# A change to a kernel

A Trainium2 kernel in raw Bass. Each change is traced through the code before it is run; then its result is given, and at the end why.

## The inputs

From the reference program:

~~~python
D_MODEL = 1024
BATCH = 1
SEQ = 2048
DEPTH = 2
CHUNK = 64
D_MIX = D_MODEL
HEAD_DIM = 64
ATT_WIDTH = D_MIX // 2
ATT_HEADS = ATT_WIDTH // HEAD_DIM
ATT_KV_HEADS = ATT_HEADS // 4
ATT_GROUP = ATT_HEADS // ATT_KV_HEADS
KV_WIDTH = ATT_KV_HEADS * HEAD_DIM
WINDOW = 128
WINDOW_CHUNKS = WINDOW // CHUNK
POOL_WIDTH = D_MIX // 4
POOL_WINDOWS = (2, 4, 8, 16)
POOL_GROUPS = len(POOL_WINDOWS)
POOL_GROUP_DIM = POOL_WIDTH // POOL_GROUPS
RET_WIDTH = D_MIX // 4
RET_HEADS = RET_WIDTH // HEAD_DIM
ROPE_BASE = 10000.0
IN_SIZES = (ATT_WIDTH, KV_WIDTH, KV_WIDTH, POOL_WIDTH, RET_WIDTH, RET_WIDTH, RET_WIDTH, RET_WIDTH)
D_IN = sum(IN_SIZES)
IN_SPLITS = [int(s) for s in np.cumsum(IN_SIZES)[:-1]]
N_EXPERTS = 32
N_EXPERT_GROUPS = 8
EXPERTS_PER_GROUP = N_EXPERTS // N_EXPERT_GROUPS
TOP_K = 2
D_EXPERT = D_MODEL // 2
EPS = 1e-6
kernel_name = "hybrid_swa_pool_retention_grouped_moe"
_drawn_inputs = setup_inputs
def setup_inputs(seed: int = 0) -> dict:
    key = jax.random.key(seed)
    ks = jax.random.split(key, 16)
    f32 = jnp.float32
    n = lambda k, shape, sc: jax.random.normal(k, shape, f32) * sc
    return {
        "x": n(ks[0], (BATCH, SEQ, D_MODEL), 1.0),
        "norm_mix": 1.0 + n(ks[1], (DEPTH, D_MODEL), 0.1),
        "w_in": n(ks[2], (DEPTH, D_MODEL, D_IN), D_MODEL ** -0.5),
        "q_norm": 1.0 + n(ks[3], (DEPTH, HEAD_DIM), 0.1),
        "k_norm": 1.0 + n(ks[4], (DEPTH, HEAD_DIM), 0.1),
        "sinks": n(ks[5], (DEPTH, ATT_HEADS), 0.5),
        "pool_w": n(ks[6], (DEPTH, POOL_GROUPS, POOL_GROUP_DIM, POOL_GROUP_DIM), POOL_GROUP_DIM ** -0.5),
        "pool_scale": 1.0 + n(ks[7], (DEPTH, POOL_WIDTH), 0.1),
        "w_out": n(ks[8], (DEPTH, D_MIX, D_MODEL), 0.5 * D_MIX ** -0.5),
        "norm_ffn": 1.0 + n(ks[9], (DEPTH, D_MODEL), 0.1),
        "router_w": n(ks[10], (D_MODEL, N_EXPERTS), D_MODEL ** -0.5),
        "router_b": n(ks[11], (N_EXPERTS,), 0.01),
        "w_gate": n(ks[12], (DEPTH, N_EXPERTS, D_MODEL, D_EXPERT), D_MODEL ** -0.5),
        "w_up": n(ks[13], (DEPTH, N_EXPERTS, D_MODEL, D_EXPERT), D_MODEL ** -0.5),
        "w_down": n(ks[14], (DEPTH, N_EXPERTS, D_EXPERT, D_MODEL), 0.5 * D_EXPERT ** -0.5),
    }
def setup_inputs(seed=0):
    import zlib
    import numpy as np
    out = dict(_drawn_inputs(seed))
    spreads = {}
    factors = {'sinks': 6.636}
    for name, (base, spread) in spreads.items():
        noise = np.random.default_rng([zlib.crc32(name.encode()), seed]).standard_normal(out[name].shape)
        drawn = base * np.exp(spread * noise) if base else spread * noise
        out[name] = __import__('jax').numpy.asarray(drawn.astype(out[name].dtype))
    for name, factor in factors.items():
        out[name] = (out[name] * factor).astype(out[name].dtype)
    return out
~~~

## The kernel

This version passes the check below. Parts that the changes do not touch are left out, as marked.

~~~python
from contextlib import ExitStack
import numpy as np
import concourse.bass as bass
from concourse import mybir
P = 128
SEQ, D, DEPTH = 2048, 1024, 2
TILES = SEQ // P
DC = D // P
DIN = 2048
HD = 64
QW, KVW, UW, RW = 512, 128, 256, 256
Q0, K0, V0 = 0, QW, QW + KVW
U0 = V0 + KVW
RQ0 = U0 + UW
RV0, RG0 = RQ0 + 2 * RW, RQ0 + 3 * RW
NE, DE = 32, 512
FC = DE // P
NT = 168
WIDTHS = (NT,) * 6 + (160,) * 2 + (152,) * 2 + (148,) * 3 + (140,) * 3 + (136,) * 8 + (P,) * 8
BLOCKS = tuple(1 + (w > P) for w in WIDTHS)
TURN_BLOCKS = sum(BLOCKS)
LANE_BLOCKS = tuple(sum(BLOCKS[b::2]) for b in range(2))
ROUNDS = -(-SEQ // NT)
STRIDE = ROUNDS * NT
PADS = 256
EPS = 1e-6
BIG = 1e30
FIRST = 4096
ARENA = 25024
WINDOWS = (2, 4, 8, 16)
# ... lines 31 to 33 left out
ALU = mybir.AluOpType
ACT = mybir.ActivationFunctionType
X = mybir.AxisListType.X
CONSTS = {}
# ... lines 38 to 44 left out
NCONST = _at
def constant_arrays():
    c = np.zeros((P, NCONST), np.float64)
    def put(name, a):
        at, n = CONSTS[name]
        c[:, at:at + n] = np.asarray(a, np.float64).reshape(P, n)
# ... lines 51 to 69 left out
    put("rev8", np.tile(8 - np.arange(8), (P, 1)))
    put("rev32", np.tile(32 - np.arange(32), (P, 1)))
    put("slot0", np.tile(STRIDE * np.arange(NE), (P, 1)))
    put("thr", np.tile(np.arange(ROUNDS), (P, 1)))
    put("keys", np.tile(32 - np.arange(32) + FIRST * 32 * (np.arange(32) == 0), (P, 1)))
    put("place32", np.tile(np.arange(32), (P, 1)))
    put("per_width", np.tile(1.0 / np.array(WIDTHS), (P, 1)))
    put("offset", np.tile((1.015 + FIRST * (np.arange(32) == 0)) / np.array(WIDTHS), (P, 1)))
# ... lines 78 to 88 left out
    both = lambda a: np.concatenate([a, a], 1)[:, :, None]
# ... lines 90 to 101 left out
def program(nc, x, small, w_in, w_out, w_gate, w_up, w_down, consts_d, rot_d, pads_d, out):
    hrows = nc.dram_tensor("hrows", (SEQ + PADS, D), F32).ap()
    table = nc.dram_tensor("table", (NE * STRIDE, 2), I32).ap()
    with ExitStack() as ctx:
        def sb(name, cols, dt=F32):
            return ctx.enter_context(nc.sbuf_tensor(name, [P, cols], dt))
        def sem(name):
            return ctx.enter_context(nc.semaphore(name))
        bank = [ctx.enter_context(nc.psum_tensor(f"bank{i}", [P, 512], F32)) for i in range(8)]
        bA, bB, bC, bD, bE, bF, bIP0, bIP1 = bank
        bIP = [bIP0, bIP1]
        cst = sb("cst", NCONST)
        def const(name, p0=0, p1=P):
            at, n = CONSTS[name]
            return cst[p0:p1, at:at + n]
        ident, before, ones, causal = (const(n) for n in ("ident", "before", "ones", "causal"))
# ... lines 118 to 132 left out
        base = sb("base", 32)
# ... lines 134 to 148 left out
        def part(phase, n):
            at = used[phase]
            used[phase] = at + n
            assert used[phase] <= ARENA, used
            return arena[:, at:at + n]
# ... lines 154 to 174 left out
        yc = part("mix", 256)
# ... lines 176 to 179 left out
        r32, oh1, oh2, pick, slots, junk = (part("mix", 32) for _ in range(6))
# ... lines 181 to 202 left out
        pe_ykv, kvd_read, ysq_ready, z_ready = sem("pe_ykv"), sem("kvd_read"), sem("ysq_ready"), sem("z_ready")
        exp_gate, silu_ready, yc_ready = sem("exp_gate"), sem("silu_ready"), sem("yc_ready")
        pe_pT, pT_ready, pe_lin, pool_ready = sem("pe_pT"), sem("pT_ready"), sem("pe_lin"), sem("pool_ready")
        pe_ycT, ycT_ready, pe_pv, attn_ready = sem("pe_ycT"), sem("ycT_ready"), sem("pe_pv"), sem("attn_ready")
        vw_ready = sem("vw_ready")
        pe_oproj, x_new = sem("pe_oproj"), sem("x_new")
        sumsq_2, h2n_ready = sem("sumsq_2"), sem("h2n_ready")
        exp_router, picks_ready, pe_rank = sem("exp_router"), sem("picks_ready"), sem("pe_rank")
        rank_read = sem("rank_read")
# ... lines 212 to 222 left out
        def gu_at(f, k, w):
            n = 2 * f + k
            return (bC, bD, bE)[n // 3][:, (n % 3) * w:(n % 3) * w + w]
        def at_width(tile, w):
            n = tile.shape[1] // NT
            return tile[:, 0:n * w].rearrange("p (n w) -> p n w", w=w)
        def blocks_to(i):
            return sum(BLOCKS[:i])
        def lane_blocks_to(i):
            return sum(BLOCKS[i % 2:i + 1:2])
        def wait_alone(e, s, value):
            e.wait_ge(s, value)
            e.sem_inc(passed, 1)
        def steps(e, run):
            run(0, 0, True, False, False)
            run(1, 1, True, True, False)
            with e.Fori(0, (TILES - 4) // 2) as i:
                run(i * 2 + 2, 0, True, True, True)
                run(i * 2 + 3, 1, True, True, True)
            run(TILES - 2, 0, True, True, True)
            run(TILES - 1, 1, True, True, True)
            run(TILES, 0, False, True, True)
            run(TILES + 1, 1, False, False, True)
        def has_next(s):
            return not isinstance(s, int) or s < TILES - 1
        def experts(run):
            for i in range(NE):
                run(i, i // 2, i % 2, WIDTHS[i])
        def half_count(l, s, b):
            if isinstance(s, int):
                return l * (TILES // 2 * 16) + (s // 2 + 1) * 16
            return l * (TILES // 2 * 16) + s * 8 + (16 if b == 0 else 8)
        def read_rounds(e, l):
            wait_alone(e, rounds_ready, l + 1)
            return e.value_load(rounds[0:1, 0:1], min_val=1, max_val=ROUNDS)
        def rows(t):
            return bass.ds(t * P, P)
        @block.sync
        def _(e):
# ... lines 262 to 266 left out
            with e.Fori(0, DEPTH) as l:
                h0 = e.snap(halves)
                def load_x(dst, full, t):
                    with e.If(l == 0):
                        e.dma_start(dst, x[rows(t), :]).then_inc(full, 16)
                    with e.Else():
                        e.dma_start(dst, out[rows(t), :]).then_inc(full, 16)
                def load_par():
                    e.dma_start(par[:, :], small[bass.ds(l, 1)].rearrange("o p n -> p (o n)")).then_inc(par_full, 16)
# ... lines 276 to 287 left out
                def rest():
                    e.dma_start(win[:, 3], w_in[bass.ds(l, 1), :, 1536:2048].rearrange(
                        "o (d p) c -> p (o d) c", p=P)).then_inc(win_full[3], 16)
                    e.dma_start(wout[:, :, :], w_out[bass.ds(l, 1)].rearrange(
                        "o (d p) c -> p (o d) c", p=P)).then_inc(wout_full, 16)
                    with e.If(l == 0):
                        wait_alone(e, x_adds, 1)
                        for k in range(PADS // P):
                            e.dma_start(hrows[SEQ + k * P:SEQ + (k + 1) * P, :], h2n).then_inc(pad_rows, 16)
                            e.dma_start(out[SEQ + k * P:SEQ + (k + 1) * P, :], h2n).then_inc(pad_rows, 16)
                    e.dma_start(table.rearrange("(p n) k -> p (n k)", p=P),
                                pads_d.rearrange("(p n) k -> p (n k)", p=P)).then_inc(table_clear, 16)
                def step(s, b, front, back, tail):
                    t0 = l * TILES + s
                    if tail:
# ... lines 303 to 323 left out
                def load_weights(i, b, n=None):
                    for g in range(2):
                        for k, w in enumerate((w_gate, w_up)):
                            src = w[bass.ds(l, 1), bass.ds(i, 1), g * 512:(g + 1) * 512, :]
                            e.dma_start(wexp[:, b, g, k * 2048:(k + 1) * 2048].rearrange("p (d f) -> p d f", d=4),
                                        src.rearrange("o u (d p) f -> p (o u d) f", p=P)).then_inc(w_full[g][b], 16)
                    if n is not None:
                        wait_alone(e, down_done, n + 1)
                    for k in range(2):
                        src = w_down[bass.ds(l, 1), bass.ds(i, 1), k * 256:(k + 1) * 256, :]
                        e.dma_start(wexp[:, b, 2, k * 2048:(k + 1) * 2048].rearrange("p (f c) -> p f c", f=2),
                                    src.rearrange("o u (f p) c -> p (o u f) c", p=P)).then_inc(w_full[2][b], 16)
                steps(e, step)
                R = read_rounds(e, l)
# ... lines 338 to 366 left out
        def _(e):
# ... lines 368 to 377 left out
            with e.Fori(0, DEPTH) as l:
                def step(s, b, front, back, tail):
                    t0 = l * TILES + s
                    o = 1 - b
                    if back:
                        wait_alone(e, silu_ready, t0)
                        wait_alone(e, z_ready, t0)
                        e.tensor_tensor(yc.rearrange("p (j a e) -> p a j e", j=2, a=2), z,
                                        sg.rearrange("p (j a e) -> p a j e", j=2, a=2), ALU.mult).then_inc(yc_ready, 1)
                    if tail:
                        wait_alone(e, slots_ready, t0 - 1)
# ... lines 389 to 422 left out
                R = read_rounds(e, l)
# ... lines 424 to 429 left out
                    def gather(i, b, w):
                        wait_alone(e, tab_full[b], (turn * LANE_BLOCKS[b] + lane_blocks_to(i)) * 16)
                        e.tensor_copy(rows_in[b][:, 0:1], tab0[:, 2 * i:2 * i + 1])
                        if w > P:
                            e.tensor_copy(rows_in[b][0:w - P, 1:2], tab1[0:w - P, 2 * i:2 * i + 1])
                        e.drain()
                        e.indirect_dma_start(xg[:, 0, :], None, hrows, bass.IndirectOffsetOnAxis(
                            ap=rows_in[b][:, 0:1].bitcast(U32), axis=0)).then_inc(gathered, 16)
                        if w > P:
                            e.indirect_dma_start(xg[0:w - P, 1, :], None, hrows, bass.IndirectOffsetOnAxis(
                                ap=rows_in[b][0:w - P, 1:2].bitcast(U32), axis=0)).then_inc(gathered, 16)
                    def targets(i, b, w):
                        e.tensor_copy(cur[b][:, 0:2], tab0[:, 2 * i:2 * i + 2])
                        if w > P:
                            e.tensor_copy(cur[b][0:w - P, 2:4], tab1[0:w - P, 2 * i:2 * i + 2])
# ... lines 445 to 457 left out
                    def expert(i, half, b, w):
                        if i >= 1:
                            wait_alone(e, pe_xT, (h * 2 + i) * 4)
                        gather(i, b, w)
                        if i < 2:
                            targets(i, b, w)
                        if i == 1:
                            e.drain().then_inc(targets_ready, 1)
                        if i >= 2:
                            add(i - 2, b, WIDTHS[i - 2])
# ... lines 468 to 473 left out
        def _(e):
# ... lines 475 to 479 left out
            with e.Fori(0, DEPTH) as l:
                e.wait_ge(par_full, (l + 1) * 16)
                def sumsq_front(s, b):
                    e.wait_ge(xf_full[b], half_count(l, s, b))
                    a(squares, xf[b], ACT.Square, accum_out=stat[:, 0:1]).then_inc(sumsq_f, 1)
                sumsq_front(0, 0)
                def step(s, b, front, back, tail):
                    t0 = l * TILES + s
                    o = 1 - b
# ... lines 489 to 497 left out
                    if front:
# ... lines 499 to 502 left out
                        a(proj[b][:, 0:512], bIP0[:, :], ACT.Copy).then_inc(proj_ready, 1)
                    if back:
                        e.wait_ge(neg_max, t0)
                        for k in range(2):
# ... lines 507 to 510 left out
                        a(stat[:, 40:48], stat[:, 32:40], ACT.Exp).then_inc(exp_done, 1)
                    if front:
                        e.wait_ge(proj_psum, t0 * 4 + 2)
                        a(proj[b][:, 512:1024], bIP1[:, :], ACT.Copy).then_inc(proj_ready, 1)
                    if tail:
                        e.wait_ge(pe_router, t0 - 1)
                        a(es, bA[:, 0:32], ACT.Exp, scale=-1.0).then_inc(exp_router, 1)
                    if back:
                        e.wait_ge(pe_ykv, t0)
                        for k in range(2):
                            a(ysq[:, k], (bE, bF)[k][:, 256:384].rearrange("p (h e) -> p h e", h=2), ACT.Square)
                        e.drain().then_inc(ysq_ready, 1)
                    if front:
                        e.wait_ge(proj_psum, t0 * 4 + 3)
                        a(proj[b][:, 1024:1536], bIP0[:, :], ACT.Copy).then_inc(proj_ready, 1)
                    if back:
                        e.wait_ge(pe_pT, t0)
                        for k in range(2):
# ... lines 529 to 533 left out
                        e.drain().then_inc(pool_ready, 1)
                    if front:
                        e.wait_ge(proj_psum, t0 * 4 + 4)
                        a(proj[b][:, 1536:2048], bIP1[:, :], ACT.Copy).then_inc(proj_ready, 1)
                    if back:
                        e.wait_ge(pe_pv, t0)
                        a(mixT[:, 0:4].rearrange("p j n -> p (j n)"), bF[:, :], ACT.Copy).then_inc(attn_ready, 1)
# ... lines 541 to 543 left out
                R = read_rounds(e, l)
                with e.Fori(0, R):
                    h = e.snap(halves)
                    def y_out(n, b, w):
                        e.wait_ge(x_adds, n)
                        for k in range(2 if w == P else 4):
                            e.wait_ge(pe_y, (n - 1) * 4 + (2 * k + 2 if w == P else k + 1))
                            m = P if k < 2 else w - P
                            a(ysb[0:m, k // 2, (k % 2) * 512:(k % 2) * 512 + 512], (bA, bB)[k % 2][0:m, :],
                              ACT.Copy, scale=cur[b][0:m, 1 + 2 * (k // 2):2 + 2 * (k // 2)].bitcast(F32)).then_inc(
                                  y_read, 2 if w == P else 1)
                    def expert(i, half, b, w):
# ... lines 556 to 566 left out
                        e.wait_ge(down_done, n + 3)
                        for k, bk in enumerate((bF, bIP0, bIP1)):
                            m = 3 if k < 2 else 2
                            a(yTs[:, 3 * k:3 * k + m].rearrange("p d n -> p (d n)"), bk[:, 0:m * w], ACT.Copy)
# ... lines 571 to 576 left out
        def _(e):
            v = nc.vector
            e.nop().then_inc(rank_read, 1)
            e.nop().then_inc(slots_free, 2)
            e.nop().then_inc(gu_done, 4)
# ... lines 582 to 585 left out
            def rstd(dst, src, n):
                w = dst.shape[1]
                val, y, t = newton[:, 0:w], newton[:, 16:16 + w], newton[:, 32:32 + w]
                v.tensor_scalar(val, src, 1.0 / n, EPS, ALU.mult, ALU.add)
                e.drain()
                v.tensor_scalar(t.bitcast(I32), val.bitcast(I32), 1, None, ALU.logical_shift_right)
                e.drain()
                v.tensor_scalar(y.bitcast(I32), t.bitcast(I32), -1.0, float(0x5f3759df), ALU.mult, ALU.add)
                e.drain()
                for k in range(3):
                    v.tensor_tensor(t, y, y, ALU.mult)
                    e.drain()
                    v.scalar_tensor_tensor(out=t, in0=t, scalar=-0.5, in1=val, op0=ALU.mult, op1=ALU.mult)
                    e.drain()
                    v.scalar_tensor_tensor(out=dst if k == 2 else y, in0=t, scalar=1.5, in1=y, op0=ALU.add, op1=ALU.mult)
                    e.drain()
            def bc(ap, shape):
                return ap.to_broadcast(shape)
            def norm_front(l, s):
                e.wait_ge(sumsq_f, l * TILES + s + 1)
                rstd(stat[:, 1:2], stat[:, 0:1], D)
            e.wait_ge(consts_full, 16)
            with e.Fori(0, DEPTH) as l:
                e.wait_ge(par_full, (l + 1) * 16)
                v.tensor_scalar(qgs[:, :], qg, HD ** -0.5, None, ALU.mult)
                v.tensor_copy(base[:, :], const("slot0"))
                v.memset(state[0], 0.0)
                e.drain()
                def hn_of(s, b):
                    norm_front(l, s)
                    v.tensor_scalar(hn, xf[b], stat[:, 1:2], None, ALU.mult).then_inc(hn_ready, 1)
                def hT_of(s):
                    e.wait_ge(pe_hnT, l * TILES + s + 1)
                    for k in range(2):
                        v.tensor_tensor(hT[:, 4 * k:4 * k + 4], (bA, bB)[k][:, :].rearrange("p (d n) -> p d n", d=4),
                                        bc(gmix[:, 4 * k:4 * k + 4].unsqueeze(2), [P, 4, P]), ALU.mult)
                    e.drain().then_inc(hT_ready, 1)
                e.wait_ge(x_adds, e.snap(halves) * 2 + 1)
                hn_of(0, 0)
                def step(s, b, front, back, tail):
                    t0 = l * TILES + s
                    o = 1 - b
                    if not (back or tail):
                        hT_of(s)
                    if back:
                        e.wait_ge(pe_qkrT, t0)
                        v.tensor_copy(rT.rearrange("p j n -> p (j n)"), bE[:, :]).then_inc(rT_ready, 1)
                    if back:
                        e.wait_ge(pe_scores, t0)
                        for k in range(2):
                            v.tensor_tensor(iT.rearrange("p (j a) n -> p a j n", a=2)[:, k],
                                            (bE, bF)[k][:, 0:256].rearrange("p (j n) -> p j n", j=2),
                                            bc(causal.unsqueeze(1), [P, 2, P]), ALU.mult)
                        e.drain().then_inc(inner_ready, 1)
                        if isinstance(s, int) and s == 1:
                            for k in range(2):
                                v.memset((bC, bD)[k][:, :].rearrange("p (g c n) -> p g c n", g=2, c=2)[:, :, 0, 64:128], -3e38)
# ... lines 643 to 651 left out
                        e.drain().then_inc(neg_max, 1)
                    if tail:
                        e.wait_ge(pe_h2T, t0 - 1)
                        for k in range(2):
                            v.tensor_tensor(h2T[:, 4 * k:4 * k + 4], (bA, bB)[k][:, :].rearrange("p (d n) -> p d n", d=4),
                                            bc(gffn[:, 4 * k:4 * k + 4].unsqueeze(2), [P, 4, P]), ALU.mult)
                        e.drain().then_inc(h2T_ready, 1)
                    if back:
                        e.wait_ge(exp_gate, t0)
                        v.tensor_scalar(eg, eg, 1.0, None, ALU.add)
                        e.drain()
                        v.reciprocal(eg, eg)
                        e.drain()
                        v.tensor_tensor(sg, eg, proj[o][:, RG0:RG0 + RW], ALU.mult).then_inc(silu_ready, 1)
                        e.wait_ge(exp_done, t0)
                        v.tensor_tensor(stat[:, 24:32], stat[:, 24:32], stat[:, 40:48], ALU.add)
                        e.drain()
                        v.reciprocal(stat[:, 24:32], stat[:, 24:32])
                        e.drain()
                        v.tensor_tensor(pr.rearrange("p a g n -> p (a g) n"), pr.rearrange("p a g n -> p (a g) n"),
                                        bc(stat[:, 24:32].unsqueeze(2), [P, 8, P]), ALU.mult).then_inc(probs_ready, 1)
                        e.wait_ge(pe_ykv, t0)
                        v.tensor_tensor(kv, bB[:, 0:128].rearrange("p (j e) -> p j e", j=2), state[o], ALU.add)
                        v.tensor_copy(dT, bB[:, 256:512].rearrange("p (j n) -> p j n", j=2))
                        e.drain().then_inc(kvd_read, 1)
                        v.tensor_tensor(state[b], kv, const("gamma").rearrange("p (j e) -> p j e", j=2), ALU.mult)
                        e.wait_ge(ysq_ready, t0)
                        v.tensor_reduce(stat[:, 48:52], ysq.rearrange("p a j e -> p (a j) e"), X, ALU.add)
                        e.drain()
                        rstd(stat[:, 48:52], stat[:, 48:52], HD)
                        for k in range(2):
                            v.tensor_tensor(z[:, k], (bE, bF)[k][:, 256:384].rearrange("p (h e) -> p h e", h=2),
                                            bc(stat[:, 48 + 2 * k:50 + 2 * k].unsqueeze(2), [P, 2, HD]), ALU.mult)
                        e.drain().then_inc(z_ready, 1)
                    if tail:
                        route(l, s, b)
                    if back:
                        e.wait_ge(pe_ycT, t0)
                        v.tensor_copy(mixT[:, 6:8].rearrange("p j n -> p (j n)"), bE[:, 0:256]).then_inc(ycT_ready, 1)
                    if front:
                        e.wait_ge(proj_ready, t0 * 4 + 2)
                        v.tensor_tensor(sq, proj[b][:, 0:640], proj[b][:, 0:640], ALU.mult)
                        e.drain()
                        v.tensor_reduce(stat[:, 52:62], sq.rearrange("p (h d) -> p h d", h=10), X, ALU.add)
                        e.drain()
                        rstd(stat[:, 52:62], stat[:, 52:62], HD)
                        v.tensor_tensor(qn.rearrange("p (h d) -> p h d", h=8), proj[b][:, 0:512].rearrange("p (h d) -> p h d", h=8),
                                        bc(stat[:, 52:60].unsqueeze(2), [P, 8, HD]), ALU.mult)
                        for k in range(2):
                            v.tensor_tensor(kn.rearrange("p (g k d) -> p g k d", g=2, k=2)[:, :, k],
                                            proj[b][:, 512:640].rearrange("p (h d) -> p h d", h=2),
                                            bc(stat[:, 60:62].unsqueeze(2), [P, 2, HD]), ALU.mult)
                        e.drain().then_inc(qk_ready, 1)
                    if tail:
                        place(l, s, b)
                    if front and has_next(s):
                        hn_of(s + 1, o)
                        if not back:
                            hT_of(s + 1)
                    if back:
                        for k in range(2):
                            e.wait_ge(pe_oproj, (t0 - 1) * 2 + k + 1)
                            if k == 0:
                                e.wait_ge(xr_full[o], half_count(l, s - 1, o))
                            cols = slice(512 * k, 512 * k + 512)
                            v.tensor_tensor(xr[o][:, cols], xr[o][:, cols], bIP[k][:, :], ALU.add).then_inc(x_new, 1)
                            if k == 0 and front and has_next(s):
                                hT_of(s + 1)
                        e.wait_ge(sumsq_2, t0)
                        rstd(stat[:, 5:6], stat[:, 4:5], D)
                        if isinstance(s, int) and s == 1:
                            e.wait_ge(pad_rows, PADS // P * 32)
                        else:
                            e.wait_ge(h_stored, (t0 - 1) * 16)
                        v.tensor_scalar(h2n, xr[o], stat[:, 5:6], None, ALU.mult).then_inc(h2n_ready, 1)
                def first_of(vals, width, top, hot, rev):
                    v.tensor_reduce(top, vals, X, ALU.max)
                    e.drain()
                    v.scalar_tensor_tensor(out=r32[:, 0:width], in0=vals, scalar=top, in1=rev, op0=ALU.is_equal, op1=ALU.mult)
                    e.drain()
                    v.tensor_reduce(top, r32[:, 0:width], X, ALU.max)
                    e.drain()
                    v.tensor_scalar(hot, rev, top, None, ALU.is_equal)
                    e.drain()
                def route(l, s, b):
                    e.wait_ge(exp_router, l * TILES + s - 1)
                    v.tensor_scalar(es, es, 1.0, None, ALU.add)
                    e.drain()
                    v.reciprocal(sc, es)
                    e.drain()
                    v.tensor_tensor(bi, sc, rb, ALU.add)
                    e.drain()
                    b4 = bi.rearrange("p (g k j) -> p g k j", g=8, k=2)
                    v.tensor_tensor(g2, b4[:, :, :, 0], b4[:, :, :, 1], ALU.max)
# ... lines 746 to 764 left out
                    first_of(mb2, 32, stat[:, 2:3], oh2, const("rev32"))
                    v.tensor_tensor(pick, oh1, oh2, ALU.add).then_inc(picks_ready, 1)
                    v.tensor_tensor_reduce(junk, oh1, sc, 1.0, 0.0, ALU.mult, ALU.add, stat[:, 6:7])
                    e.drain()
                    v.tensor_tensor_reduce(junk, oh2, sc, 1.0, 0.0, ALU.mult, ALU.add, stat[:, 7:8])
                    e.drain()
                    v.tensor_tensor(stat[:, 3:4], stat[:, 6:7], stat[:, 7:8], ALU.add)
                    e.drain()
                    v.reciprocal(stat[:, 3:4], stat[:, 3:4])
                    e.drain()
                def place(l, s, b):
                    t0 = l * TILES + s
                    e.wait_ge(slots_free, t0 - 1)
                    v.tensor_scalar(pay[b][:, :].bitcast(F32).rearrange("p (k c) -> p k c", k=2)[:, :, 1], stat[:, 6:8],
                                    stat[:, 3:4], None, ALU.mult)
                    v.tensor_copy(pay[b][:, :].rearrange("p (k c) -> p k c", k=2)[:, :, 0], tok[:, :])
                    e.drain()
                    v.tensor_scalar(tok[:, :], tok[:, :], float(P), None, ALU.add)
                    e.wait_ge(pe_rank, t0 - 1)
                    v.tensor_tensor(slots, bA[:, 32:64], base[:, :], ALU.add)
                    e.drain()
                    v.tensor_tensor(base[:, :], bA[:, 64:96], base[:, :], ALU.add)
                    v.tensor_tensor_reduce(junk, oh1, slots, 1.0, 0.0, ALU.mult, ALU.add, slotf[:, 0:1])
                    e.drain()
                    v.tensor_tensor_reduce(junk, oh2, slots, 1.0, 0.0, ALU.mult, ALU.add, slotf[:, 1:2])
                    e.drain().then_inc(rank_read, 1)
                    v.tensor_copy(sloti[b][:, :], slotf).then_inc(slots_ready, 1)
                v.tensor_copy(tok[:, :], bc(const("token"), [P, 2]))
                e.drain()
                steps(e, step)
                v.tensor_tensor(base[:, :], base[:, :], const("slot0"), ALU.subtract)
                e.drain()
                v.scalar_tensor_tensor(out=keys[:, :], in0=base[:, :], scalar=32.0, in1=const("keys"), op0=ALU.mult, op1=ALU.add)
                e.drain()
                v.tensor_tensor_reduce(junk, keys[:, :], ident[:, 0:32], 1.0, 0.0, ALU.mult, ALU.add, ranks[:, 0:1])
                e.drain()
                v.tensor_scalar(junk, keys[:, :], ranks[:, 0:1], None, ALU.is_gt)
                e.drain()
                v.tensor_reduce(ranks[:, 1:2], junk, X, ALU.add)
                e.drain()
                for k, what in enumerate((ranks[:, 0:1], const("token"))):
                    v.scalar_tensor_tensor(out=hot_keys[:, 32 * k:32 * k + 32], in0=const("place32"), scalar=ranks[:, 1:2],
                                           in1=bc(what, [P, 32]), op0=ALU.is_equal, op1=ALU.mult)
# ... lines 808 to 823 left out
                R = read_rounds(e, l)
                with e.Fori(0, R):
                    h = e.snap(halves)
                    def x_in(n, w):
                        xT = at_width(xT_all, w)
                        for k in range(4):
                            e.wait_ge(pe_xT, n * 4 + k + 1)
                            v.tensor_tensor(xT[:, 2 * k:2 * k + 2], (bA, bB)[k % 2][:, 0:2 * w].rearrange("p (d n) -> p d n", d=2),
                                            bc(gffn[:, 2 * k:2 * k + 2].unsqueeze(2), [P, 2, w]), ALU.mult).then_inc(xT_read, 1)
                    x_in(h * 2, WIDTHS[0])
                    def expert(i, half, b, w):
                        n = h * 2 + i
                        sgm, hTm = at_width(sgm_all, w), at_width(hTm_all, w)
                        e.wait_ge(silu_done, n * 3 + 1)
                        v.tensor_tensor(hTm[:, 0], sgm[:, 0], gu_at(0, 1, w), ALU.mult).then_inc(hid_ready, 1)
                        e.wait_ge(silu_done, n * 3 + 2)
                        v.tensor_tensor(hTm[:, 1:3], sgm[:, 1:3], bD[:, 0:3 * w].rearrange("p (k n) -> p k n", n=w)[:, 0::2],
                                        ALU.mult).then_inc(hid_ready, 1)
                        e.wait_ge(silu_done, n * 3 + 3)
                        v.tensor_tensor(hTm[:, 3], sgm[:, 3], gu_at(3, 1, w), ALU.mult).then_inc(hid_ready, 1)
                        if i < NE - 1:
                            x_in(n + 1, WIDTHS[i + 1])
# ... lines 846 to 848 left out
        def _(e):
# ... lines 850 to 852 left out
            e.reg_mov(turns, 0)
            mm = nc.tensor.matmul
            def tr(dst, src, m=P):
                return nc.tensor.transpose(dst, src, ident[0:m, 0:m])
            e.wait_ge(consts_full, 16)
            with e.Fori(0, DEPTH) as l:
                e.wait_ge(y_read, e.snap(halves) * 8 + 1)
                e.wait_ge(par_full, (l + 1) * 16)
                def step(s, b, front, back, tail):
                    t0 = l * TILES + s
                    o = 1 - b
                    first = isinstance(s, int) and s == 1
                    def chunk(n, part=(0, DC)):
                        if not front:
                            return
                        if part[0] == 0:
                            if n == 0:
                                e.wait_ge(hT_ready, t0 + 1)
                            e.wait_ge(win_full[n], (l + 1) * 16)
                            if n < 2 and tail:
                                e.wait_ge(x_new, (t0 - 2) * 2 + n + 1)
                            if n >= 2 or first:
                                e.wait_ge(proj_ready, t0 * 4 + n - 1)
                        for d in range(*part):
                            i = mm(bIP[n % 2][:, :], hT[:, d], win[:, n, d], start=(d == 0), stop=(d == DC - 1))
                        if part[1] == DC:
                            i.then_inc(proj_psum, 1)
                    def y_at(a, j):
                        return (bE, bF)[a][:, 256 + 64 * j:320 + 64 * j]
                    def hn_transposes(t):
                        e.wait_ge(hn_ready, l * TILES + t + 1)
                        for d in range(DC):
                            i = tr((bA, bB)[d // 4][:, (d % 4) * P:(d % 4) * P + P], hn[:, d * P:(d + 1) * P])
                        i.then_inc(pe_hnT, 1)
                    if not (back or tail):
                        hn_transposes(s)
                    if not front:
                        e.wait_ge(rank_read, t0 - 1)
                        e.wait_ge(pool_ready, t0 - 1)
                    if back:
                        if not first:
                            e.wait_ge(pT_ready, t0 - 1)
                            e.wait_ge(ycT_ready, t0 - 1)
                        e.wait_ge(qk_ready, t0)
                        for j in range(4):
                            tr(bC[:, j * P:(j + 1) * P], qn[:, j * P:(j + 1) * P])
                        for g in range(2):
                            tr(bD[:, g * P:(g + 1) * P], kn[:, g * P:(g + 1) * P])
                        e.wait_ge(rope_ready, t0)
                        for j in range(4):
                            i = tr(bE[:, j * P:(j + 1) * P], rk[:, j * P:(j + 1) * P])
                        i.then_inc(pe_qkrT, 1)
                    chunk(0)
                    if back:
                        e.wait_ge(qkT_ready, t0)
                        for g in range(2):
                            for c in range(2):
                                for a in range(2):
                                    ph = slice(64 * a, 64 * a + 64)
                                    q = qT[ph, g, c].rearrange("p j n -> p (j n)")
                                    at = (2 * g + c) * P
                                    dst = (bC, bD)[a]
# ... lines 915 to 917 left out
                                    else:
                                        keys = kTr[ph, g, :, o]
                                    mm(dst[:, at:at + P].rearrange("p (c n) -> p c n", c=2), q, keys, start=True, stop=True)
                        if not first:
                            e.wait_ge(attn_ready, t0 - 1)
                            e.wait_ge(z_ready, t0 - 1)
                        e.wait_ge(rT_ready, t0)
                        for j in range(2):
                            for a in range(2):
                                ph = slice(64 * a, 64 * a + 64)
                                mm((bE, bF)[a][:, j * P:(j + 1) * P], rT[ph, 2 + j], rT[ph, j], start=True, stop=True)
                        for j in range(2):
                            for a in range(2):
                                ph = slice(64 * a, 64 * a + 64)
                                i = mm(y_at(a, j), rT[ph, j], state[o][ph, j], start=False, stop=False, skip_group_check=True)
                        i.then_inc(pe_scores, 1)
                    if tail:
                        e.wait_ge(h2n_ready, t0 - 1)
                        for d in range(DC):
                            i = tr((bA, bB)[d // 4][:, (d % 4) * P:(d % 4) * P + P], h2n[:, d * P:(d + 1) * P])
                        i.then_inc(pe_h2T, 1)
                    chunk(1)
                    if tail:
                        e.wait_ge(h2T_ready, t0 - 1)
                        for d in range(DC):
                            i = mm(bA[:, 0:32], h2T[:, d], rw[:, d], start=(d == 0), stop=(d == DC - 1))
                        i.then_inc(pe_router, 1)
                    chunk(2, (0, 4))
                    if back:
                        u = proj[o][:, U0:U0 + UW]
                        rv = proj[o][:, RV0:RV0 + RW]
                        for h in range(4):
                            ph = slice(64 * (h % 2), 64 * (h % 2) + 64)
                            mm(bB[ph, 64 * (h // 2):64 * (h // 2) + 64], rk[:, 256 + 64 * h:320 + 64 * h],
                               rv[:, 64 * h:64 * h + 64], start=True, stop=True)
                        for j in range(2):
                            for last in ((False,) if first else (False, True)):
                                for g in (2 * j, 2 * j + 1):
                                    ph = slice(64 * (g % 2), 64 * (g % 2) + 64)
                                    dst = bB[ph, 256 + P * j:256 + P * j + P]
                                    cols = slice(64 * g, 64 * g + 64)
                                    if first:
                                        mm(dst, u[:, cols], pool_first[:, g], start=True, stop=True)
                                    elif not last:
                                        mm(dst, u[:, cols], pool_cur[:, g], start=True, stop=False)
                                    else:
                                        mm(dst, upv[b][:, cols], pool_prev[:, g], start=False, stop=True)
                        e.wait_ge(inner_ready, t0)
                        for a in range(2):
                            for j in range(2):
                                hh = 2 * j + a
                                i = mm(y_at(a, j), iT[:, hh], rv[:, 64 * hh:64 * hh + 64], start=False, stop=True, skip_group_check=True)
                        i.then_inc(pe_ykv, 1)
                    chunk(2, (4, DC))
                    if back:
                        e.wait_ge(probs_ready, t0)
                        for a in range(2):
                            for g in range(4):
                                i = tr((bC, bD)[a][:, g * P:(g + 1) * P], pr[:, a, g])
                        i.then_inc(pe_pT, 1)
                        wait_alone(e, kvd_read, t0)
                        for j in range(2):
                            i = mm(bB[:, P * j:P * j + P], pw[:, j], dT[:, j], start=True, stop=True)
                        i.then_inc(pe_lin, 1)
                        e.wait_ge(yc_ready, t0)
                        for j in range(2):
                            i = tr(bE[:, j * P:(j + 1) * P], yc[:, j * P:(j + 1) * P])
                        i.then_inc(pe_ycT, 1)
                    chunk(3, (0, 4))
                    if back:
                        e.wait_ge(pT_ready, t0)
                        e.wait_ge(vw_ready, t0)
                        for g in range(2):
                            for c in range(2):
                                for a in range(2):
                                    ph = slice(64 * a, 64 * a + 64)
                                    val = (v0w[o] if c == 0 else proj[o][:, V0:V0 + KVW])[:, 64 * g:64 * g + 64]
                                    dst = bF[ph, :].rearrange("p (j n) -> p j n", j=4)[:, 2 * g:2 * g + 2, 64 * c:64 * c + 64]
                                    i = mm(dst, val, prT[:, a, 2 * g + c], start=True, stop=True)
                        i.then_inc(pe_pv, 1)
                    if tail:
                        e.wait_ge(picks_ready, t0 - 1)
                        mm(bA[:, 32:64], before, pick, start=True, stop=True)
                        mm(bA[:, 64:96], ones, pick, start=True, stop=True).then_inc(pe_rank, 1)
                    chunk(3, (4, DC))
                    if back:
                        e.wait_ge(wout_full, (l + 1) * 16)
                        e.wait_ge(pool_ready, t0)
                        e.wait_ge(ycT_ready, t0)
                        for k in range(2):
                            if front:
                                e.wait_ge(proj_ready, t0 * 4 + 3 + k)
                            elif k == 0:
                                e.wait_ge(x_new, (t0 - 2) * 2 + 2)
                            for n, d in enumerate((4, 5, 6, 7, 0, 1, 2, 3)):
                                if n == 4 and k == 0:
                                    e.wait_ge(attn_ready, t0)
                                i = mm(bIP[k][:, :], mixT[:, d], wout[:, d, 512 * k:512 * k + 512], start=(n == 0), stop=(n == DC - 1))
                            i.then_inc(pe_oproj, 1)
                            if k == 0 and front and has_next(s):
                                if tail:
                                    e.wait_ge(rank_read, t0)
                                hn_transposes(s + 1)
                    elif front:
                        hn_transposes(s + 1)
                steps(e, step)
                e.wait_ge(keys_ready, l + 1)
                mm(bB[:, 0:64], ones, hot_keys[:, :], start=True, stop=True).then_inc(pe_order, 1)
                R = read_rounds(e, l)
                e.wait_ge(x_new, (l + 1) * TILES * 2)
                wait_alone(e, rank_read, (l + 1) * TILES + 1)
                with e.Fori(0, R):
                    h = e.snap(halves)
                    turn = e.snap(turns)
                    def x_in(i, n, w, ks=range(4)):
                        if ks[0] == 0:
                            e.wait_ge(gathered, (turn * TURN_BLOCKS + blocks_to(i + 1)) * 16)
                        for k in ks:
                            if k < 2 and i >= 2:
                                e.wait_ge(y_read, (n - 1) * 4 + k)
                            if k >= 2:
                                e.wait_ge(xT_read, n * 4 + k - 1)
                            for j in range(2):
                                d = 2 * k + j
                                at = (bA, bB)[k % 2][:, j * w:j * w + w]
                                last = tr(at[:, 0:P], xg[:, 0, d * P:(d + 1) * P])
                                if w > P:
                                    last = tr(at[:, P:w], xg[0:w - P, 1, d * P:(d + 1) * P], w - P)
                            last.then_inc(pe_xT, 1)
                    def y_out(n, w, ks=range(4)):
# ... lines 1048 to 1050 left out
                        for k in ks:
                            if k >= 2 and w == P:
                                continue
                            if k >= 2:
                                wait_alone(e, y_read, (n - 1) * 4 + k)
                            m0, m = (0, P) if k < 2 else (P, w - P)
                            for j in range(4):
                                d = 4 * (k % 2) + j
                                i = tr((bA, bB)[k % 2][0:m, j * P:(j + 1) * P], yTs[:, d, m0:m0 + m])
                            i.then_inc(pe_y, 2 if w == P else 1)
                    def hidden(b, f, k, d, w):
                        xT = at_width(xT_all, w)
                        lhs = wexp[:, b, d // 4, k * 2048 + d % 4 * 512 + f * P:k * 2048 + d % 4 * 512 + f * P + P]
                        start = d == 0 and k == 0 and f != 1
                        return mm(gu_at(f, k, w), lhs, xT[:, d, 0:w], start=start, stop=(d == DC - 1), skip_group_check=True)
                    e.wait_ge(y_read, h * 8 + 1)
                    x_in(0, h * 2, WIDTHS[0])
                    def expert(i, half, b, w):
# ... lines 1069 to 1072 left out
                        for d in range(4):
                            for k in range(2):
                                for f in range(FC):
                                    hidden(b, f, k, d, w)
                            if i > 0 and d >= 1:
                                y_out(n, WIDTHS[i - 1], ((0, 1), (2,), (3,))[d - 1])
                        wait_alone(e, w_full[1][b], (h + half + 1) * 32)
# ... lines 1080 to 1088 left out
                        for f in range(FC):
                            if f != 2:
                                wait_alone(e, hid_ready, n * 3 + (1, 2, 2, 3)[f])
                            for d in range(DC):
                                lhs = wexp[:, b, 2, f * D + d * P:f * D + d * P + P]
                                dst = (bF, bIP0, bIP1)[d // 3][:, (d % 3) * w:(d % 3) * w + w]
                                j = mm(dst, lhs, hTm[:, f, 0:w], start=(f == 0 and d % 3 == 0), stop=(f == FC - 1), skip_group_check=True)
                            if f < 2 and i < NE - 1:
                                x_in(i + 1, n + 1, WIDTHS[i + 1], (f + 2,))
                        j.then_inc(down_done, 1)
# ... lines 1099 to 1102 left out
_SMALL = ["norm_mix", "norm_ffn", "q_norm", "k_norm", "sinks", "pool_w", "pool_scale", "router_w", "router_b"]
def kernel(**inputs):
# ... lines 1105 to 1112 left out
    args = [nc.dram_tensor(name, a.shape, mybir.dt.from_np(a.dtype), kind="ExternalInput").ap()
            for name, a in arrays.items()]
    out = nc.dram_tensor("out", (SEQ + PADS, D), F32, kind="ExternalOutput").ap()
# ... lines 1116 to 1119 left out
~~~

## The check

Each version is built for the chip and then run in the instruction-level simulator with its race detector on. The run must end, and the outputs must be finite and agree with the reference within bounds. A version can fail by a data race, a semaphore race, a deadlock, NaN or inf, wrong values, a read of memory that it has not written, or a refusal by the build. The simulator fills memory that was never written with NaN and refuses most reads of bytes that still belong to an earlier tile. The race detector takes semaphore waits and drains, with what follows from them, as order. Queue order serves between TensorE's matmuls and transposes, except in the row-tile case below; on another engine it does not order a compute instruction's write after an earlier compute instruction's read, whatever the distance. It also counts as data races, when nothing orders them, two engines on one PSUM bank and 32-partition quadrant, reads included; two matmuls from different row tiles of one tiling mode into one bank and quadrant; and two Pool instructions in which different Q7 cores both read or both write the same 16 partitions, the cores being counted from each operand's start partition. A wait on an engine's compute instruction covers its earlier compute instructions. Most reads of SBUF or PSUM bytes last written under another tensor's name are refused, padding included.

## Change 1, to the kernel above

~~~diff
--- before.py
+++ after.py
@@ -670,6 +670,9 @@
                         e.drain()
                         v.tensor_tensor(pr.rearrange("p a g n -> p (a g) n"), pr.rearrange("p a g n -> p (a g) n"),
                                         bc(stat[:, 24:32].unsqueeze(2), [P, 8, P]), ALU.mult).then_inc(probs_ready, 1)
+                    if front and has_next(s):
+                        hn_of(s + 1, o)
+                    if back:
                         e.wait_ge(pe_ykv, t0)
                         v.tensor_tensor(kv, bB[:, 0:128].rearrange("p (j e) -> p j e", j=2), state[o], ALU.add)
                         v.tensor_copy(dT, bB[:, 256:512].rearrange("p (j n) -> p j n", j=2))
@@ -702,12 +705,8 @@
                                             proj[b][:, 512:640].rearrange("p (h d) -> p h d", h=2),
                                             bc(stat[:, 60:62].unsqueeze(2), [P, 2, HD]), ALU.mult)
                         e.drain().then_inc(qk_ready, 1)
-                    if tail:
-                        place(l, s, b)
-                    if front and has_next(s):
-                        hn_of(s + 1, o)
-                        if not back:
-                            hT_of(s + 1)
+                    if front and has_next(s) and not back:
+                        hT_of(s + 1)
                     if back:
                         for k in range(2):
                             e.wait_ge(pe_oproj, (t0 - 1) * 2 + k + 1)
@@ -717,6 +716,8 @@
                             v.tensor_tensor(xr[o][:, cols], xr[o][:, cols], bIP[k][:, :], ALU.add).then_inc(x_new, 1)
                             if k == 0 and front and has_next(s):
                                 hT_of(s + 1)
+                            if k == 0 and tail:
+                                place(l, s, b)
                         e.wait_ge(sumsq_2, t0)
                         rstd(stat[:, 5:6], stat[:, 4:5], D)
                         if isinstance(s, int) and s == 1:
@@ -724,6 +725,8 @@
                         else:
                             e.wait_ge(h_stored, (t0 - 1) * 16)
                         v.tensor_scalar(h2n, xr[o], stat[:, 5:6], None, ALU.mult).then_inc(h2n_ready, 1)
+                    elif tail:
+                        place(l, s, b)
                 def first_of(vals, width, top, hot, rev):
                     v.tensor_reduce(top, vals, X, ALU.max)
                     e.drain()
@@ -781,9 +784,9 @@
                     e.drain()
                     v.tensor_scalar(tok[:, :], tok[:, :], float(P), None, ALU.add)
                     e.wait_ge(pe_rank, t0 - 1)
-                    v.tensor_tensor(slots, bA[:, 32:64], base[:, :], ALU.add)
-                    e.drain()
-                    v.tensor_tensor(base[:, :], bA[:, 64:96], base[:, :], ALU.add)
+                    v.tensor_tensor(slots, bE[:, 384:416], base[:, :], ALU.add)
+                    e.drain()
+                    v.tensor_tensor(base[:, :], bE[:, 416:448], base[:, :], ALU.add)
                     v.tensor_tensor_reduce(junk, oh1, slots, 1.0, 0.0, ALU.mult, ALU.add, slotf[:, 0:1])
                     e.drain()
                     v.tensor_tensor_reduce(junk, oh2, slots, 1.0, 0.0, ALU.mult, ALU.add, slotf[:, 1:2])
@@ -884,6 +887,10 @@
                         for d in range(DC):
                             i = tr((bA, bB)[d // 4][:, (d % 4) * P:(d % 4) * P + P], hn[:, d * P:(d + 1) * P])
                         i.then_inc(pe_hnT, 1)
+                    def rank(t0):
+                        e.wait_ge(picks_ready, t0 - 1)
+                        mm(bE[:, 384:416], before, pick, start=True, stop=True)
+                        mm(bE[:, 416:448], ones, pick, start=True, stop=True).then_inc(pe_rank, 1)
                     if not (back or tail):
                         hn_transposes(s)
                     if not front:
@@ -893,6 +900,8 @@
                         if not first:
                             e.wait_ge(pT_ready, t0 - 1)
                             e.wait_ge(ycT_ready, t0 - 1)
+                        if tail:
+                            e.wait_ge(rank_read, t0 - 1)
                         e.wait_ge(qk_ready, t0)
                         for j in range(4):
                             tr(bC[:, j * P:(j + 1) * P], qn[:, j * P:(j + 1) * P])
@@ -979,10 +988,6 @@
                         for j in range(2):
                             i = mm(bB[:, P * j:P * j + P], pw[:, j], dT[:, j], start=True, stop=True)
                         i.then_inc(pe_lin, 1)
-                        e.wait_ge(yc_ready, t0)
-                        for j in range(2):
-                            i = tr(bE[:, j * P:(j + 1) * P], yc[:, j * P:(j + 1) * P])
-                        i.then_inc(pe_ycT, 1)
                     chunk(3, (0, 4))
                     if back:
                         e.wait_ge(pT_ready, t0)
@@ -995,28 +1000,31 @@
                                     dst = bF[ph, :].rearrange("p (j n) -> p j n", j=4)[:, 2 * g:2 * g + 2, 64 * c:64 * c + 64]
                                     i = mm(dst, val, prT[:, a, 2 * g + c], start=True, stop=True)
                         i.then_inc(pe_pv, 1)
-                    if tail:
-                        e.wait_ge(picks_ready, t0 - 1)
-                        mm(bA[:, 32:64], before, pick, start=True, stop=True)
-                        mm(bA[:, 64:96], ones, pick, start=True, stop=True).then_inc(pe_rank, 1)
+                        e.wait_ge(yc_ready, t0)
+                        for j in range(2):
+                            i = tr(bE[:, j * P:(j + 1) * P], yc[:, j * P:(j + 1) * P])
+                        i.then_inc(pe_ycT, 1)
                     chunk(3, (4, DC))
+                    if tail and not back:
+                        rank(t0)
                     if back:
                         e.wait_ge(wout_full, (l + 1) * 16)
                         e.wait_ge(pool_ready, t0)
-                        e.wait_ge(ycT_ready, t0)
                         for k in range(2):
                             if front:
                                 e.wait_ge(proj_ready, t0 * 4 + 3 + k)
                             elif k == 0:
                                 e.wait_ge(x_new, (t0 - 2) * 2 + 2)
-                            for n, d in enumerate((4, 5, 6, 7, 0, 1, 2, 3)):
-                                if n == 4 and k == 0:
+                            for n, d in enumerate((4, 5, 0, 1, 2, 3, 6, 7)):
+                                if n == 2 and k == 0:
                                     e.wait_ge(attn_ready, t0)
+                                if n == 6 and k == 0:
+                                    e.wait_ge(ycT_ready, t0)
                                 i = mm(bIP[k][:, :], mixT[:, d], wout[:, d, 512 * k:512 * k + 512], start=(n == 0), stop=(n == DC - 1))
                             i.then_inc(pe_oproj, 1)
+                            if k == 0 and tail:
+                                rank(t0)
                             if k == 0 and front and has_next(s):
-                                if tail:
-                                    e.wait_ge(rank_read, t0)
                                 hn_transposes(s + 1)
                     elif front:
                         hn_transposes(s + 1)
~~~

### Trace

1. The hunks, in order.
- Vector `step`: `hn_of(s + 1, o)` moves up between `probs_ready` and the `pe_ykv` wait. It touches `xf[o]`, `hn`, `stat[:, 0:2]`, `newton`, `sumsq_f`, `hn_ready`.
- Vector: `place` and the old `hn_of` leave the spot after `qk_ready`; `hT_of(s + 1)` stays there for step 0 only.
- Vector: `place` goes after `hT_of(s + 1)` at `k == 0`, or into `elif tail` when there is no back.
- `place` reads `bE[:, 384:448]` instead of `bA[:, 32:96]`.
- TensorE: new helper `rank(t0)` writes bE 384:448 after `picks_ready`.
- TensorE: `rank_read >= t0 - 1` is added ahead of the qn/kn/rk transposes.
- TensorE: the `yc_ready` wait and the yc transposes into bE 0:256 move from before `chunk(3, (0, 4))` to after the `pe_pv` matmuls. The rank matmuls leave that spot.
- TensorE: the output projection takes d in the order 4,5,0..3,6,7, with `ycT_ready` at n == 6; `rank` follows k == 0; the `rank_read` wait before `hn_transposes` is removed.

2. Early `hn_of`: is `hn` still being read? At s = 2, `hT_of(2)` ran on Vector in step 1 after `pe_hnT` reached 3, so the transposes that read tile 2's `hn` are complete. In step 0, `hT_of(0)` waited for `pe_hnT` 1. The overwrite is ordered. `newton` is shared, but every `rstd` ends with `e.drain()`.

3. Can the early `sumsq_f` wait deadlock? It needs `sumsq_f >= l*16 + s + 2`, and the Scalar line issuing `sumsq_front(s + 1, o)` is among the left-out lines of `step`. If it came after Scalar's `pe_pv` wait there would be a cycle through `kvd_read`. The printed lines do not show it there, so no finding rests on it.

4. Rank counts. `rank_read` starts at 1 from the nop. The first tail is t0 = 2: the new wait needs 1, `pe_rank` becomes 1, and `place` waits for `pe_rank >= 1` and raises `rank_read` to 2. At t0 = 3 the wait needs 2. After layer 0, s = 2..17 has given 16 increments, total 17; layer 1 starts its tails at t0 = 18 and needs 17. The counts hold, and the rk transposes over bE 0:512 cannot overtake `place`'s reads.

5. Does `rank` collide in bE or clear a live group? It follows the `ycT_ready` wait at n == 6, so Vector's copy of bE 0:256 is complete. The `y_at` accumulation in bE ended with `stop=True` before `pe_ykv`. By the PSUM page of the Trainium skill, `start=True` clears written bits over bank and quadrants but not data, and no group is open in bE then. At s = 17, with no back, `rank_read >= t0 - 1` near the top covers the previous `place`. Closed.

6. Removed `rank_read` before `hn_transposes(s + 1)`: who still reads bA or bB? `place` has left bA. Scalar's router `Exp` on bA is covered because `route` waits for `exp_router` before `picks_ready`, which `rank` waits for just ahead. Scalar's reading of bB for pooling is behind `pool_ready`, and Vector's is behind `kvd_read`. Closed.

7. Late `place`: a cycle? PE goes oproj k = 0, rank, hn transposes; Vector goes add k = 0, `hT_of`, `place`. Both waits are met in that order. Pool waits for `slots_ready` after yc; the old `slots_ready` also depended on `pe_rank`, issued after `pe_pv`, so nothing `pe_pv` needs for t0 can sit behind that Pool wait. `pick`, `oh1`, `oh2` and `stat[:, 3]`, `6:8` are not rewritten between `route` and `place` in the printed lines.

8. Projection order: d 4,5 are behind `pool_ready`, 0..3 behind `attn_ready`, 6,7 behind `ycT_ready`. For k = 1 all have passed. Closed.

9. The yc transposes moved. What did their wait protect besides `yc`? Take s = 2, t0 = 2. `yc_ready` comes from Pool after `wait_alone(e, z_ready, t0)`, so it implied that Vector had finished
`v.tensor_tensor(z[:, k], (bE, bF)[k][:, 256:384]...)`.
For k = 1 that instruction reads bF columns 256:384 on all partitions. In the old order PE waited for `yc_ready` before `dst = bF[ph, :]...` of the pv matmuls. Now those matmuls come first. Over g, c and a they write all 512 columns of bF, in both partition halves.

10. Does another wait order the z read before pv? The PE waits from `pe_ykv` onward, besides `win_full[3]`, which SP's weight load raises:
- `probs_ready` t0: Vector increments it before its `pe_ykv` wait, so before z.
- `kvd_read` t0: raised by the drain after `kv` and `dT`; state, the ysq reduce, `rstd` and z all come later.
- `proj_ready` t0*4+1 and +2, for chunks 2 and 3: Scalar increments, issued after `ysq_ready` at most. That covers Scalar's own bF read, not Vector's.
- `pT_ready` t0: it covers copying bC and bD after `pe_pT`. The printed Vector stream after `neg_max` has no such copy, and GpSimd cannot access PSUM, so it belongs to Scalar. Its lines are partly left out, but nothing printed ties it to `z_ready`.
- `vw_ready` t0: its producer is left out. Were it Pool, step 7 shows it cannot follow the slots wait of step t0, and the only Pool work ahead of that wait is yc, which increments `yc_ready` alone.

So none of the printed waits covers it; `z_ready` at `t0 - 1`, earlier in the PE step, covers only the previous tile.

11. Follow it. After `ysq_ready`, Vector performs a reduce, a drain and a full `rstd` of three Newton rounds before reading bF. PE needs only the transposes, `pe_lin`, half of chunk 3 and Scalar's pT copy before it writes bF. Nothing orders the two. This is both an overwrite of y values still unread and two engines on one bank and quadrant, which the PSUM page calls `PSUM_COLLISION`. It appears from the first back step, s = 1, and repeats every step. bE stays safe, since its yc transposes still follow `yc_ready`.

12. Weighing: the rank move, the counts and the projection order hold. The missing `z_ready` cover ahead of the pv writes to bF is an unordered pair whatever the timing. Corrupted y could also give wrong values, but the race is met first. A hidden-line deadlock through `sumsq_f` is only possible. The forecast is a data race on bF between Vector's z read and TensorE's pv matmuls.

Verdict before the run: it fails with a data race (chance of passing: 4 in 100).

### Result

The version failed with a data race.

~~~text
PsumBankConflict: PSUM bank conflict (core 0): PE WRITE(bank5) and the earlier DVE READ(bank5) both use PSUM bank 5, partitions 0-31, and nothing orders them: the earlier instruction is DVE instruction #98 and engine PE is only synchronized with DVE instructions through #82.
Prior Instruction I-5361 : DVE TensorTensor out=[dt.float32@arena_set+22144:[[25024, 128], [1, 128]]] in=[dt.float32@bank5_set+256:[[512, 128], [1, 128]], dt.float32@stat_set+50:[[64, 128], [1, 2], [0, 64]]] op=AluOpType.mult 
Current Instruction I-8039 :  PE Matmult wait:S[vw_ready]>=R[PE_tmp_7869] out=[dt.float32@bank5_set:[[512, 64], [128, 2], [1, 64]]] in=[dt.float32@arena_set+18816:[[25024, 128], [1, 128]], dt.float32@arena_set+19840:[[25024, 128], [1, 64]]] start_tensor_calc=True stop_tensor_calc=True tile_size=(128, 64) tile_position=(0, 0) 
~~~

## Trying a fix

Steps 9 to 11 found it: the DVE TensorTensor #98 reading bank5 is the k = 1 z product on bF, and the PE Matmult is pv. PE is synchronized only through #82. The pv matmuls need `z_ready` at `t0`, which `yc_ready` formerly implied; the move can stay.

~~~diff
--- before.py
+++ after.py
@@ -991,4 +991,5 @@
                     chunk(3, (0, 4))
                     if back:
+                        e.wait_ge(z_ready, t0)
                         e.wait_ge(pT_ready, t0)
                         e.wait_ge(vw_ready, t0)
~~~

Vector raises `z_ready` to t0 with the drain after both z products, so the pv matmuls follow the read of bF. That needs `pe_ykv` and `ysq_ready`, both reachable before pv; the earlier order already waited for more through `yc_ready`, so no new cycle arises. Pool's yc work and the moved transposes remain free of pv's start. The remaining risk is a second fault behind the first, most likely through left-out lines around the early `sumsq_f` wait. Chance of passing: 86 in 100.

The patched version passed the check.

The run confirms that `z_ready` at `t0` ahead of pv closes the race, that no deadlock follows, and that the outputs agree; the patched version was not run on a chip. It cures the fault and adds only the missing order, giving up the overlap of pv with Vector's z work; the rest of the change stays. The moved transposes are not free of pv's start, as the try put it: they stand behind pv in TensorE's queue, and it is pv that does not wait for Pool's yc work. The forecast's doubt about `sumsq_f` rests on left-out lines. No printed place shows the same slip: bE's transposes still follow `yc_ready`.

## Why change 1 failed

The rule is the PSUM page's of the Trainium skill: a TensorE write and a VectorE read on one bank and 32-partition quadrant must be ordered, and the check counts an unordered pair as a race. Before the change `e.wait_ge(yc_ready, t0)` stood ahead of pv, and Pool raises that semaphore only after `wait_alone(e, z_ready, t0)`. A chip would be harmed if the accesses overlap: by that page, `PSUM_COLLISION` is raised and colliding reads mostly return wrong data (not run). If pv wrote first without overlapping the read, z would take pv's values in place of y.

The trace in hindsight. Steps 9 to 11 decided it. Step 10 has a false part: `proj_ready` "issued after `ysq_ready` at most. That covers Scalar's own bF read". Scalar issues increments t0*4+1 and t0*4+2 before its `Square` reads and the `ysq_ready` drain, so neither covers them; they precede Scalar's `pe_pT` wait and so fall to `pT_ready`, if Scalar raises it. The producers of `pT_ready` and `vw_ready` were inferred, since those lines are left out; the message confirms that neither carried the z read. In the patched version `z_ready` covers Scalar's reads as well, because Vector waits for `ysq_ready` before z.

Step 10 also lists the chunk 2 wait (t0*4+1) among the waits from `pe_ykv` onward; PE runs it in `chunk(2, (0, 4))`, before `pe_ykv`. Step 11's list of PE work leaves out `chunk(2, (4, DC))`, which changes nothing in the finding.

Step 3 rested on left-out lines. The patched version keeps the early `hn_of` and passes, which settles that deadlock doubt for the simulator. Step 6's Scalar read of bB also rests on left-out lines.

To carry over. When a wait moves later past PSUM accesses, follow its semaphore back through every engine that feeds it, and check whether it also ordered another engine's read or write in a bank and quadrant that those accesses use.
